# A change to a kernel

A Trainium2 kernel in raw Bass. Each change is traced through the code before it is run; then its result is given, and at the end why.

## The inputs

From the reference program:

~~~python
D_MODEL = 1024
BATCH = 1
SEQ = 512
DEPTH = 1
DEC_BATCH = 1
DEC_SEQ = 32
PAST_LEN = 128
CHUNK = 64
QBLOCK = 128
H_D = 4
DK_D = 64
DV_D = 128
H_R = 4
DK_R = 128
DV_R = 128
MIX_WIDTH = H_D * DV_D + H_R * DV_R
IN_COLS = 2 * H_D * 2 * DK_D + H_D * DV_D + 2 * H_R * DK_R + 2 * H_R * DV_R
N_MEM = 256
H_X = 4
HD_X = D_MODEL // H_X
PEER_HEADS = 8
N_KEYS = 128
N_EXPERTS = N_KEYS * N_KEYS
PEER_TOPK = 16
D_KEY = 256
PEER_BLOCK = 256
EPS = 1e-6
kernel_name = 'hybrid_diffattn_retnet_peer_stream_step'
_drawn_inputs = setup_inputs
def setup_inputs(seed: int = 0) -> dict:
    key = jax.random.key(seed)
    ks = jax.random.split(key, 32)
    nrm = lambda k, shape, s: jax.random.normal(k, shape, jnp.float32) * s
    gain = lambda k, shape: 1.0 + 0.01 * jax.random.normal(k, shape, jnp.float32)
    return {
        'x_prompt': nrm(ks[0], (BATCH, SEQ, D_MODEL), 1.0),
        'x_sample': nrm(ks[1], (DEC_BATCH, DEC_SEQ, D_MODEL), 1.0),
        'mem_prompt': nrm(ks[2], (BATCH, N_MEM, D_MODEL), 1.0),
        'cache_da_k': nrm(ks[3], (DEPTH, DEC_BATCH, PAST_LEN, H_D, 2, DK_D), 1.0),
        'cache_da_v': nrm(ks[4], (DEPTH, DEC_BATCH, PAST_LEN, H_D, DV_D), 1.0),
        'state_ret': nrm(ks[5], (DEPTH, DEC_BATCH, H_R, DK_R, DV_R), 1.0),
        'cache_mem_k': nrm(ks[6], (DEPTH, DEC_BATCH, N_MEM, H_X, HD_X), 1.0),
        'cache_mem_v': nrm(ks[7], (DEPTH, DEC_BATCH, N_MEM, H_X, HD_X), 1.0),
        'g_mix': gain(ks[8], (DEPTH, D_MODEL)),
        'w_in': nrm(ks[9], (DEPTH, D_MODEL, IN_COLS), D_MODEL ** -0.5),
        'lam_q1': nrm(ks[10], (DEPTH, DK_D), 0.1),
        'lam_k1': nrm(ks[11], (DEPTH, DK_D), 0.1),
        'lam_q2': nrm(ks[12], (DEPTH, DK_D), 0.1),
        'lam_k2': nrm(ks[13], (DEPTH, DK_D), 0.1),
        'g_da': gain(ks[14], (DEPTH, H_D, DV_D)),
        'g_ret': gain(ks[15], (DEPTH, H_R, DV_R)),
        'w_out': nrm(ks[16], (DEPTH, MIX_WIDTH, D_MODEL), MIX_WIDTH ** -0.5),
        'g_cross': gain(ks[17], (DEPTH, D_MODEL)),
        'g_mem': gain(ks[18], (DEPTH, D_MODEL)),
        'w_xq': nrm(ks[19], (DEPTH, D_MODEL, D_MODEL), D_MODEL ** -0.5),
        'w_xk': nrm(ks[20], (DEPTH, D_MODEL, D_MODEL), D_MODEL ** -0.5),
        'w_xv': nrm(ks[21], (DEPTH, D_MODEL, D_MODEL), D_MODEL ** -0.5),
        'w_xo': nrm(ks[22], (DEPTH, D_MODEL, D_MODEL), D_MODEL ** -0.5),
        'g_ffn': gain(ks[23], (DEPTH, D_MODEL)),
        'w_pq': nrm(ks[24], (DEPTH, D_MODEL, PEER_HEADS * D_KEY), D_MODEL ** -0.5),
        'peer_k1': nrm(ks[25], (DEPTH, PEER_HEADS, N_KEYS, D_KEY // 2), (D_KEY // 2) ** -0.5),
        'peer_k2': nrm(ks[26], (DEPTH, PEER_HEADS, N_KEYS, D_KEY // 2), (D_KEY // 2) ** -0.5),
        'peer_u': nrm(ks[27], (DEPTH, N_EXPERTS, D_MODEL), D_MODEL ** -0.5),
        'peer_v': nrm(ks[28], (DEPTH, N_EXPERTS, D_MODEL), PEER_HEADS ** -0.5),
        'g_final': gain(ks[29], (D_MODEL,)),
    }
def setup_inputs(seed=0):
    import zlib
    import numpy as np
    out = dict(_drawn_inputs(seed))
    spreads = {}
    factors = {'g_mix': 2.877,
     'lam_q1': 5.719,
     'g_da': 19.953,
     'g_ret': 5.601,
     'g_cross': 8.0,
     'g_mem': 5.785,
     'g_ffn': 29.264,
     'g_final': 34.167,
     'cache_da_k': 7.273,
     'cache_da_v': 8.0}
    for name, (base, spread) in spreads.items():
        noise = np.random.default_rng([zlib.crc32(name.encode()), seed]).standard_normal(out[name].shape)
        drawn = base * np.exp(spread * noise) if base else spread * noise
        out[name] = __import__('jax').numpy.asarray(drawn.astype(out[name].dtype))
    for name, factor in factors.items():
        out[name] = (out[name] * factor).astype(out[name].dtype)
    return out
~~~

## The kernel

This version passes the check below. Parts that the changes do not touch are left out, as marked.

~~~python
from contextlib import ExitStack
import numpy as np
import concourse.bass as bass
from concourse import mybir
ALU = mybir.AluOpType
ACT = mybir.ActivationFunctionType
AX_X = mybir.AxisListType.X
F32 = mybir.dt.float32
F32R = mybir.dt.float32r
BF16 = mybir.dt.bfloat16
U32 = mybir.dt.uint32
P = 128
D = 1024
C = D // P
TP, TS = 512, 32
T = TP + TS
HT = T // 2
TILES = [(0, 128), (128, 128), (256, 128), (384, 128), (512, 32)]
NT = len(TILES)
HEADS = 4
DK = 64
PAST = 128
CHUNK = 64
MEM = 256
# ... lines 25 to 32 left out
NPAR = 8
QD, KD, VD, QR, KR, VR, GR = range(7)
# ... lines 35 to 37 left out
SLOTS = 7
# ... lines 39 to 41 left out
def block_number(i, b):
    return i * 7 + {QD: 0, KD: 1, VD: 2, KR: 3, QR: 4, VR: 5, GR: 6}[b]
HALF_SLOT = {QD: 0, KD: 1, VD: 0, KR: 1, QR: 0, VR: 0, GR: 1}
# ... lines 45 to 49 left out
S_MV1, S_QD, S_KD, S_VD = range(4)
RAW_SLOT = {QD: S_QD, KD: S_KD, VD: S_VD, QR: S_QR, KR: S_KR, VR: S_VR, GR: S_GR}
# ... lines 52 to 56 left out
NG = TS
ND = 384
NTD = ND // P
# ... lines 60 to 79 left out
STEPS = P // KG
# ... lines 81 to 85 left out
class Plan:
    def __init__(self, nc, start):
        self.nc, self.end, self.start_of = nc, start, {}
    def place(self, name, shape, dt=F32):
        at = -(-self.end // 32) * 32
        self.start_of[name] = at
        self.end = at + (2 if dt == BF16 else 4) * int(np.prod(shape[1:]))
        return self.nc.alloc_sbuf_tensor_at(name, shape, dt, offset=at)
class Steps:
    def __init__(self, eng, sem):
        self.eng, self.sem, self.here = eng, sem, 0
# ... lines 97 to 99 left out
    def link(self, ins):
        ins.then_inc(self.sem, 1)
        self.here += 1
        self.eng.wait_ge(self.sem, self.here)
def encoder_step(nc, d):
    with ExitStack() as whole:
        def sem(name):
            return whole.enter_context(nc.semaphore(name))
        plan = Plan(nc, nc.sbuf_base)
        xT = plan.place("xT", [P, C, T])
        sq = plan.place("sq", [P, 2, T])
        sq_sum = plan.place("sq_sum", [P, T])
        rms = plan.place("rms", [P, T])
        ident = plan.place("ident", [P, P])
        ones = plan.place("ones", [P, P])
        eps = plan.place("eps", [P, 2])
        gains = plan.place("gains", [P, 5, C])
        par = plan.place("par", [P, HEADS, NPAR])
        iota = plan.place("iota", [P, P])
        table = plan.place("table", [P, 1])[:]
        lam_in = plan.place("lam_in", [P, 4, DK])
        lam = plan.place("lam", [P, 4])
        rcol = plan.place("rcol", [P, NT])
        wring = plan.place("wring", [P, SLOTS, C, P])
        bank = [whole.enter_context(nc.psum_tensor(f"bank{b}", [P, 512], F32)) for b in range(8)]
        x_landed = [sem(f"x_landed{p}") for p in range(4)]
        const_landed = sem("const_landed")
        w_landed = [sem(f"w_landed{s}") for s in range(SLOTS)]
# ... lines 128 to 133 stand in the diff
        in_done, in_taken = sem("in_done"), sem("in_taken")
# ... lines 135 to 146 left out
        wo_done, wo_taken = sem("wo_done"), sem("wo_taken")
        xo_done, xo_taken = sem("xo_done"), sem("xo_taken")
        mem_landed = sem("mem_landed")
        x_done, x_taken = sem("x_done"), sem("x_taken")
# ... lines 151 to 155 left out
            sem("xt_taken"), sem("xpv_ready"), sem("xpv_taken"))
# ... lines 157 to 163 stand in the diff
        sc_ready, sc_taken = sem("sc_ready"), sem("sc_taken")
        dif_ready, gexp_ready, head_ready = sem("dif_ready"), sem("gexp_ready"), sem("head_ready")
# ... lines 166 to 172 stand in the diff
        ag_landed = [sem("ag_landed0"), sem("ag_landed1")]
# ... lines 174 to 185 left out
        hs = [halves.place(n, [P, C, T], F32R) for n in ("h_hi", "h_lo")]
        us01 = [halves.place(n, [P, 2, C, P], F32R) for n in ("u_hi", "u_lo")]
        front = Plan(nc, halves.end)
        def fr(name, shape, dt=F32):
            return front.place(name, shape, dt)
        dist = fr("dist", [P, TP])
        dist_s = fr("dist_s", [P, PAST + TS])
        decay = fr("decay", [P, HEADS, P])
        cross_scale = fr("cross_scale", [P, HEADS, P])
        mixedT = fr("mixedT", [P, C, T])
        memT = fr("memT", [P, C, MEM])
        memn = fr("memn", [P, C, MEM])
        hp = fr("hp", [P, NPAR])
        qdT, kdT, qrT, krT, grT = (fr(n, [P, T]) for n in ("qdT", "kdT", "qrT", "krT", "grT"))
        vd, vr, kn = (fr(n, [P, NT, P]) for n in ("vd", "vr", "kn"))
        ck, cv, st_in = fr("ck", [P, PAST]), fr("cv", [P, P]), fr("st_in", [P, P])
        S = fr("S", [P, 2, 2, TP])
# ... lines 203 to 205 left out
        sqo = fr("sqo", [P, T])
        rmo = fr("rmo", [P, T])
# ... lines 208 to 217 left out
        vT = xqT[:, 0]
        over_mem = Plan(nc, front.start_of["memT"])
        h2 = [over_mem.place("h2_hi", [P, C, T], F32R)]
        assert over_mem.end <= front.start_of["kdT"]
        over_S = Plan(nc, front.start_of["S"])
        h2.append(over_S.place("h2_lo", [P, C, T], F32R))
        assert over_S.end <= front.start_of["st"]
        assert front.end <= ZEROS_AT
        zeros = Plan(nc, ZEROS_AT).place("zeros", [P, ZW])
        first = Plan(nc, halves.end)
        us23 = [first.place(n, [P, 2, C, P], F32R) for n in ("u_hi_2", "u_lo_2")]
        us = [[us01[k][:, q] for q in range(2)] + [us23[k][:, q] for q in range(2)] for k in range(2)]
# ... lines 230 to 263 left out
        ret.end = max(ret.end, late_at + 56 * 1024)
# ... lines 265 to 307 left out
        def half(h):
# ... lines 309 to 320 stand in the diff
        def made(i, u):
            return i * TURN + (U_FIRST + u + 1)
        def room(i, u):
# ... lines 324 to 329 stand in the diff
            eng.wait_ge(st_stored, 32 + 32 * HEADS)
# ... lines 331 to 333 left out
        def _(sp):
            for s in (*act_stored, kd_stored, mk_stored, mv_stored):
# ... lines 336 to 352 stand in the diff
            turn_weights(0, GR, S_GR)
# ... lines 354 to 359 left out
            def after(s, n):
# ... lines 361 to 367 stand in the diff
                sp.dma_start(d["vds_out"][h], vd[0:TS, 4]).then_inc(vd_stored, 16)
# ... lines 369 to 385 left out
            split(block_number(0, KD))
# ... lines 387 to 393 stand in the diff
                turn_weights(i + 1, KD, S_KD)
# ... lines 395 to 427 left out
                clear(i * 12 + 11)
# ... lines 429 to 435 stand in the diff
            split(block_number(last, KR))
            weights(2, d["w_out"][1])
            sp.wait_ge(in_done, made(last, U_MK0))
# ... lines 439 to 599 left out
        def _(pool):
            def low(n, slot, dst, hi):
                pool.wait_ge(hi_ready, n + 1)
# ... lines 603 to 613 stand in the diff
                    pool.tensor_tensor(to[1][:, c], mixedT[:, c], to[0][:, c].bitcast(F32),
                                       ALU.subtract).then_inc(mixed_low, 1)
# ... lines 616 to 632 stand in the diff
                    low_mixed(0, MIXED_EARLY, hs)
# ... lines 634 to 712 left out
            for n, c in enumerate(SQ_POOLED):
                pool.wait_ge(sq_ready, C * NORM_FINAL + c + 1)
                if n == 0:
                    pool.tensor_copy(sq_sum2[:], sq[:, 0, 0:TP]).then_inc(sq_pooled, 1)
                else:
                    pool.wait_ge(sq_pooled, n)
# ... lines 719 to 760 stand in the diff
                    for h in range(2):
                        m = product(outs[h][:, 0:HT], slot, c, h, c == 0, c == C - 1, of)
                        if c == C - 1:
                            m.then_inc(done, 1)
                    if free and c < C - 1:
                        m.then_inc(chunk_free, 1)
            def project(i, b, free, first=0):
                halves_ready(block_number(i, b))
                for h in range(2):
                    pe.wait_ge(in_taken, free + h)
                    for c in range(C):
                        m = product(bank[(first + h) % 2][:, 0:HT], HALF_SLOT[b], c, h, c == 0, c == C - 1)
                    m.then_inc(in_done, 1)
# ... lines 774 to 838 left out
            def sums(src, ready_sem, value, done):
                pe.wait_ge(ready_sem, value)
# ... lines 841 to 847 stand in the diff
                project(i, QR, room(i, U_QR), first=U_QR)
# ... lines 849 to 866 left out
# ... lines 867 to 872 stand in the diff
                    m = pe.transpose(out, krT[:, tile_cols(t)], ident[:])
                m.then_inc(in_done, 2)
# ... lines 875 to 912 left out
# ... lines 913 to 926 stand in the diff
# ... lines 927 to 951 left out
# ... lines 952 to 958 stand in the diff
                halves_ready(N_XQ + (turn * 2 + b))
# ... lines 960 to 1034 left out
            def unit(n, j, h, slot):
                pe.wait_ge(unit_taken, n * 2 + (h + 1))
                out = bank[(2 * j + h + 2) % 4][:, 0:HT]
                for c in range(C):
                    m = product(out, slot, c, h, c == 0, c == C - 1)
                m.then_inc(unit_done, 1)
            def two_heads(i, first, last):
                for j in range(2):
                    for s in range(2):
# ... lines 1044 to 1059 stand in the diff
                    pe.wait_ge(pk_landed[j], i * 16 + 16)
# ... lines 1061 to 1072 left out
            def first_products(g, j, pooled):
                pe.wait_ge(hi_ready, g * GROUP + (FRONT + NPQ + j + 1))
                if pooled:
                    pe.wait_ge(lo_ready, g * GROUP + (FRONT + NPQ + j + 1))
                else:
# ... lines 1078 to 1084 stand in the diff
            pe.wait_ge(sc_taken, 1 + PH)
# ... lines 1086 to 1149 left out
        def _(act):
            def squares(chunk, src, n, parity):
                act.wait_ge(sq_used, chunk + 1)
                act.activation(sq[:, parity, 0:n], src, ACT.Square).then_inc(sq_ready, 1)
# ... lines 1154 to 1168 stand in the diff
            LOADS = {QD: (32, 16), KD: (32, 16), VD: (32, 16), QR: (32, 16), KR: (32, 32),
                     VR: (16, 16), GR: (16, 16)}
# ... lines 1171 to 1180 stand in the diff
                for m in range(C):
                    if blocks[m] is not None:
                        act.wait_ge(done, 2 * (m + 1))
                        split_high(*blocks[m], m % 2)
                    act.wait_ge(taken, 2 * m + 4)
                    act.activation(to[0][:, m], xT[:, m], ACT.Copy, scale=gains[:, k, m:m + 1]).then_inc(xh_ready, 1)
                    squares(C * k + m, xT[:, m], T, m % 2)
            for s, n in ((in_taken, 2), (at_taken, 1), (ro_copied, 1), (drms_ready, 1), (xe_ready, 1),
# ... lines 1189 to 1207 stand in the diff
            def unit_T(n, dst, fn=ACT.Copy, scale=1.0, first=0):
# ... lines 1209 to 1216 stand in the diff
                    keys = (t + 1) * P if t < 4 else PAST + TS
# ... lines 1218 to 1273 left out
                act.wait_ge(in_done, made(i, U_KT + 1))
                act.wait_ge(par_ready, i + 1)
                act.activation(kn[:, 0:4].rearrange("p t n -> p (t n)"), bank[0][:], ACT.Copy,
# ... lines 1277 to 1282 stand in the diff
                act.activation(sqo[:], od[:], ACT.Square).then_inc(dsq_ready, 1)
# ... lines 1284 to 1315 left out
                else:
                    for h in range(2):
# ... lines 1318 to 1334 stand in the diff
            blocks = [((b + 1) % 4, 16 * (2 * HEADS + 1 + b // 4)) for b in range(2, C)]
# ... lines 1336 to 1402 left out
            def two_heads(i, first, last):
                for j in range(2):
                    for s in range(2):
# ... lines 1406 to 1412 left out
                        for h in range(2):
                            act.wait_ge(unit_done, i * 8 + (4 + 2 * b + h + 1))
                            act.activation(qpT[:, s, half(h)], bank[(2 * b + h + 2) % 4][:, 0:HT],
# ... lines 1416 to 1425 stand in the diff
                    if first and j == 0:
                        act.wait_ge(rcol_ready, 2)
# ... lines 1428 to 1514 left out
            act.activation(rms[:, TP:T], bank[1][:, 0:NG], ACT.Sqrt, scale=1.0 / D,
                           bias=eps[:, 0:1]).then_inc(rms_s_ready, 1)
# ... lines 1517 to 1550 stand in the diff
                                  ALU.subtract).then_inc(last_low, 1)
            for s, n in ((s_taken, 1), (pv_taken, 2), (mixed_ready, 2), (wo_taken, 2), (xo_taken, 2),
                         (xpv_taken, 2)):
                dve.sem_inc(s, n)
# ... lines 1555 to 1576 stand in the diff
                dve.sem_inc(par_ready, 1)
# ... lines 1578 to 1607 left out
                for t in range(NT):
                    biased(t)
                    if t >= 2:
# ... lines 1611 to 1617 stand in the diff
                dve.tensor_tensor(qs[:, TP:T], qrT[:, TP:T], cross_scale[:, i, 0:TS], ALU.mult)
# ... lines 1619 to 1667 left out
                dve.wait_ge(gate_ready, i + 1)
                dve.tensor_tensor(mixedT[:, HEADS + i], ro[:], grT[:], ALU.mult).then_inc(mixed_ready, 1)
# ... lines 1670 to 1680 stand in the diff
                        dve.wait_ge(done, 2 * b + h + 1)
                        x = xT[:, b, half(h)]
                        dve.tensor_tensor(x, bank[h][:, 0:HT], x, ALU.add).then_inc(taken, 1)
                    for c in ([b - 1] if b else []) + ([b] if b == C - 1 else []):
                        low_of_x(k, highs, c, to)
                        add_squares(C * k + c, T, c % 2)
# ... lines 1687 to 1693 stand in the diff
                dve.wait_ge(x_taken, turn * 4 + 2 * b + 2 + 2)
                dve.tensor_tensor(xqT[:, b], (qrT, krT)[b][:], rms[:], ALU.mult).then_inc(xq_ready, 1)
# ... lines 1696 to 1731 left out
# ... lines 1732 to 1738 stand in the diff
            dve.wait_ge(rcol_ready, 1)
            dve.reciprocal(rcol[:, 0:NT - 1], rcol[:, 0:NT - 1])
            dve.reciprocal(rcol[0:TS, NT - 1:NT], rcol[0:TS, NT - 1:NT]).then_inc(rcol_ready, 1)
# ... lines 1742 to 1756 left out
            def low(n, s):
                dve.wait_ge(hi_ready, n + (FRONT + NPQ + 1))
                dve.tensor_tensor(us[1][s], wring[:, s], us[0][s].bitcast(F32), ALU.subtract).then_inc(low_ready, 1)
# ... lines 1760 to 1838 left out
            for p in range(PH):
                step.restart()
                for n, cost in enumerate(top_head(p)):
                    if p >= 2:
                        work(cost)
                    if waiting is not None and (n == 3 * NT - 1 if waiting == 0 else lows >= GROUP * EXP_AFTER[waiting] + 2):
                        finished(waiting)
# ... lines 1846 to 1854 stand in the diff
                    dve.sem_inc(dif_ready, 1)
                    waiting, unit = unit, unit + 1
# ... lines 1857 to 1998 left out
    par = np.zeros((P, HEADS, NPAR))
# ... lines 2000 to 2004 left out
    par = par.astype(np.float32)
# ... lines 2006 to 2016 left out
    outs = {
        "y": (P, C, T), "kd_out": (HEADS, P, T), "vd_out": (HEADS, P, 4, P), "vds_out": (HEADS, TS, P),
        "st_out": (HEADS, 2, P, P), "mk_out": (HEADS, P, 2, MEM), "mv_out": (HEADS, P, 2, MEM),
    }
# ... lines 2021 to 2041 left out
~~~

## The check

Each version is built for the chip and then run in the instruction-level simulator with its race detector on. The run must end, and the outputs must be finite and agree with the reference within bounds. A version can fail by a data race, a semaphore race, a deadlock, NaN or inf, wrong values, a read of memory that it has not written, or a refusal by the build. The simulator fills memory that was never written with NaN and refuses most reads of bytes that still belong to an earlier tile.

## Change 1, to the kernel above

~~~diff
--- before.py
+++ after.py
@@ -128,6 +128,8 @@
         sq_ready, sq_used, rms_ready = sem("sq_ready"), sem("sq_used"), sem("rms_ready")
         sums_ready = sem("sums_ready")
         h_ready = sem("h_ready")
+        gains_landed, half_high, half_low = sem("gains_landed"), sem("half_high"), sem("half_low")
+        inverse_ready, col_ready, scaled = sem("inverse_ready"), sem("col_ready"), sem("scaled")
         vec, passed = sem("vec_steps"), sem("waits_passed")
         lam_ready = sem("lam_ready")
         out_stored = sem("out_stored")
@@ -157,7 +159,6 @@
         mk_stored, mv_stored = sem("mk_stored"), sem("mv_stored")
         unit_done, unit_taken = sem("unit_done"), sem("unit_taken")
         hi_ready, lo_ready = sem("hi_ready"), sem("lo_ready")
-        hc_ready, hhi_ready = sem("hc_ready"), sem("hhi_ready")
         xh_ready, xl_ready, hx_ready, rcol_ready = sem("xh_ready"), sem("xl_ready"), sem("hx_ready"), sem("rcol_ready")
         chunk_free = sem("chunk_free")
         pk_landed = [sem("pk_landed0"), sem("pk_landed1")]
@@ -166,7 +167,7 @@
         zero_ready, zero_landed = sem("zero_ready"), sem("zero_landed")
         scattered = [sem(f"scattered{t}") for t in range(NTD)]
         act_stored = [sem(f"act_stored{j}") for j in range(GROUP)]
-        gate_ready, odd_ready = sem("gate_ready"), sem("odd_ready")
+        gate_ready = sem("gate_ready")
         first_high, first_low = sem("first_high"), sem("first_low")
         mixed_high, mixed_low, last_low = sem("mixed_high"), sem("mixed_low"), sem("last_low")
         wf_ready, whi_ready = sem("wf_ready"), sem("whi_ready")
@@ -309,12 +310,14 @@
             return slice(h * HT, (h + 1) * HT)
         def tile_cols(t):
             return slice(TILES[t][0], TILES[t][0] + TILES[t][1])
-        CONSTS = [(ident, "ident"), (ones, "ones"), (eps, "eps"), (gains, "gains"), (par, "par"),
-                  (iota, "iota"), (lam_in, "lam"), (dist, "dist"), (decay, "decay"),
-                  (cross_scale, "cross_scale")]
+        CONSTS = [(ones, "ones"), (eps, "eps"), (ident, "ident"), (lam_in, "lam"), (par, "par"),
+                  (iota, "iota"), (dist, "dist"), (decay, "decay"), (cross_scale, "cross_scale")]
         NCONST = 16 * (len(CONSTS) + 1)
         NORM_MIX, NORM_MEM, NORM_CROSS, NORM_FFN, NORM_FINAL = range(5)
-        H_FINAL = 2 * C
+        H_FINAL = C
+        HALVES_MIX, HALVES_CROSS, HALVES_FFN, HALVES_FIRST = 0, C, 2 * C, 3 * C
+        SCALED_FIRST, SCALED_TURN = 2, 5
+        S_OF_QR, S_OF_KR, S_OF_GR, S_OF_QD, S_OF_KD = 1, 2, 3, 4, 5
         MIXED_EARLY = [c for c in range(C) if c % HEADS < HEADS - 1]
         MIXED_LAST = [HEADS - 1, 2 * HEADS - 1]
         CROSS_EARLY, CROSS_LAST = list(range(2 * (HEADS - 1))), [2 * HEADS - 2, 2 * HEADS - 1]
@@ -324,6 +327,8 @@
             return i * TURN + (U_FIRST + u + 1)
         def in_sbuf(i, u):
             return i * TURN + (U_FIRST + u + 3)
+        def scaled_of(i, b):
+            return i * SCALED_TURN + (SCALED_FIRST + b)
         def results_stored(eng):
             eng.wait_ge(kd_stored, 16 + 16 * HEADS)
             eng.wait_ge(vd_stored, 32 + 32 * HEADS)
@@ -336,17 +341,22 @@
                 sp.sem_inc(s, 16)
             for s in (vd_stored, st_stored):
                 sp.sem_inc(s, 32)
-            for q in range(4):
+            def load_x(q):
                 sp.dma_start(xT[:, 2 * q:2 * q + 2], d["x"][:, 2 * q:2 * q + 2]).then_inc(x_landed[q], 16)
-            for tile, name in CONSTS:
-                sp.dma_start(tile[:], d[name]).then_inc(const_landed, 16)
-            sp.dma_start(dist_s[0:TS, :], d["dist_s"]).then_inc(const_landed, 16)
             def weights(slot, src):
                 sp.dma_start(wring[:, slot], src).then_inc(w_landed[slot], 16)
             def turn_weights(h, b, slot):
                 weights(slot, d["w_in"][h, b])
-            for b, slot in ((QD, S_QD), (KD, S_KD), (VD, S_VD)):
-                turn_weights(0, b, slot)
+            sp.dma_start(gains[:], d["gains"]).then_inc(gains_landed, 16)
+            load_x(0)
+            turn_weights(0, QD, S_QD)
+            turn_weights(0, KD, S_KD)
+            for q in range(1, 4):
+                load_x(q)
+            for tile, name in CONSTS:
+                sp.dma_start(tile[:], d[name]).then_inc(const_landed, 16)
+            sp.dma_start(dist_s[0:TS, :], d["dist_s"]).then_inc(const_landed, 16)
+            turn_weights(0, VD, S_VD)
             sp.dma_start(memT[:], d["mem"]).then_inc(mem_landed, 16)
             turn_weights(0, QR, S_QR)
             turn_weights(0, VR, S_VR)
@@ -361,7 +371,7 @@
                 sp.wait_ge(s, n)
                 sp.sem_inc(passed, 1)
             def store_differential(h, keys, values):
-                after(in_taken, keys)
+                after(scaled, keys)
                 sp.dma_start(d["kd_out"][h], kdT[:]).then_inc(kd_stored, 16)
                 after(in_taken, values)
                 sp.dma_start(d["vd_out"][h], vd[:, 0:4]).then_inc(vd_stored, 16)
@@ -387,7 +397,7 @@
             turn_weights(0, KR, S_KR)
             split(block_number(0, VD))
             weights(S_MK1, d["w_x"][0, MK + 1])
-            store_differential(0, 2 + 4, 2 + 8)
+            store_differential(0, SCALED_FIRST, 2 + 8)
             sp.wait_ge(zero_ready, 1)
             with sp.Fori(0, HEADS - 1) as i:
                 split(block_number(i, KR))
@@ -429,7 +439,7 @@
                 store_states(i)
                 after(ro_ready, i + 1)
                 head_cache(i + 1)
-                store_differential(i + 1, in_sbuf(i, U_KD + 1), in_sbuf(i, U_VDT + 1))
+                store_differential(i + 1, scaled_of(i, S_OF_KD), in_sbuf(i, U_VDT + 1))
             last = HEADS - 1
             split(block_number(last, QR))
             weights(S_MV1, d["w_x"][last, MV + 1])
@@ -603,11 +613,13 @@
                 pool.tensor_tensor(dst, wring[:, slot], hi.bitcast(F32), ALU.subtract).then_inc(lo_ready, 1)
             def low_block(n, raw, slot):
                 low(n, raw, us[1][slot], us[0][slot])
-            def low_odd(before):
-                for c in range(1, C, 2):
-                    pool.wait_ge(hhi_ready, C * before + c + 1)
-                    pool.tensor_tensor(hs[1][:, c], mixedT[:, c], hs[0][:, c].bitcast(F32),
-                                       ALU.subtract).then_inc(odd_ready, 1)
+            def low_part(slot, dst, high, done, part):
+                pool.wait_ge(*high)
+                pool.tensor_tensor(us[1][dst][:, part], wring[:, slot, part], us[0][dst][:, part].bitcast(F32),
+                                   ALU.subtract).then_inc(done, 1)
+            def scale(tile, filled):
+                pool.wait_ge(in_taken, filled)
+                pool.tensor_tensor(tile[:], tile[:], rms[:], ALU.mult).then_inc(scaled, 1)
             def low_mixed(first, chunks, to):
                 for k, c in enumerate(chunks):
                     pool.wait_ge(mixed_high, first + k + 1)
@@ -616,17 +628,32 @@
             def of_head(i, b):
                 low_block(block_number(i, b), RAW_SLOT[b], HALF_SLOT[b])
             pool.memset(zeros[:], 0).then_inc(zero_ready, 1)
-            for b in (QD, KD, VD, KR, QR):
-                of_head(0, b)
-                if b == QD:
-                    low_odd(0)
+            for n, b in enumerate((QD, KD)):
+                low_part(RAW_SLOT[b], HALF_SLOT[b], (half_high, n + 1), half_low, slice(0, C // 2))
+                low_part(RAW_SLOT[b], HALF_SLOT[b], (hi_ready, n + 1), lo_ready, slice(C // 2, C))
+            of_head(0, VD)
+            of_head(0, KR)
+            pool.wait_ge(inverse_ready, 1)
+            scale(qdT, 2 + 2)
+            scale(kdT, 2 + 4)
+            of_head(0, QR)
+            def retention(i):
+                of_head(i, VR)
+                scale(qrT, in_sbuf(i, U_QR + 1))
+                of_head(i, GR)
+                scale(krT, in_sbuf(i, U_KR + 1))
             with pool.Fori(0, HEADS - 1) as i:
-                of_head(i, VR)
-                of_head(i, GR)
-                for b in (QD, KD, VD, KR, QR):
-                    of_head(i + 1, b)
-            of_head(HEADS - 1, VR)
-            of_head(HEADS - 1, GR)
+                retention(i)
+                of_head(i + 1, QD)
+                of_head(i + 1, KD)
+                scale(grT, in_sbuf(i, U_GR + 1))
+                of_head(i + 1, VD)
+                scale(qdT, in_sbuf(i, U_QD + 1))
+                scale(kdT, in_sbuf(i, U_KD + 1))
+                of_head(i + 1, KR)
+                of_head(i + 1, QR)
+            retention(HEADS - 1)
+            scale(grT, in_sbuf(HEADS - 1, U_GR + 1))
             for b in range(C):
                 low_block(N_WO + b, (b + 1) % 4, b % 2)
                 if b == 1:
@@ -719,42 +746,32 @@
                     pool.tensor_tensor(sq_sum2[:], sq_sum2[:], sq[:, 0, 0:TP], ALU.add).then_inc(sq_pooled, 1)
         @block.tensor
         def _(pe):
-            def norm_sums(k, n):
+            def norm_sums(k, n, of=sq_sum, by_token=False):
                 pe.wait_ge(sq_used, C * (k + 1) + 2)
                 if k:
                     pe.wait_ge(rms_ready, k)
                 if n == T:
-                    pe.matmul(bank[6][:, 0:HT], ones[:], sq_sum[:, 0:HT], start=True, stop=True)
-                    m = pe.matmul(bank[7][:, 0:HT], ones[:], sq_sum[:, HT:T], start=True, stop=True)
+                    pe.matmul(bank[6][:, 0:HT], ones[:], of[:, 0:HT], start=True, stop=True)
+                    m = pe.matmul(bank[7][:, 0:HT], ones[:], of[:, HT:T], start=True, stop=True)
                 else:
-                    m = pe.matmul(bank[6][:, 0:n], ones[:], sq_sum[:, 0:n], start=True, stop=True)
-                if k != NORM_FFN:
-                    m.then_inc(sums_ready, 1)
+                    m = pe.matmul(bank[6][:, 0:n], ones[:], of[:, 0:n], start=True, stop=True)
+                if by_token:
+                    for t in range(NT):
+                        rows = TILES[t][1]
+                        m = pe.matmul(bank[7][0:rows, HT + t:HT + t + 1], of[:, tile_cols(t)],
+                                      ones[:, 0:1], start=True, stop=True)
+                m.then_inc(sums_ready, 1)
             pe.sem_inc(unit_done, 4)
-            pe.wait_ge(const_landed, NCONST)
-            norm_sums(NORM_MIX, T)
             def passes(out, whi, wlo, xhi, xlo, first, last):
                 pe.matmul(out, whi, xhi, start=first, stop=False)
                 pe.matmul(out, whi, xlo, start=False, stop=False)
                 return pe.matmul(out, wlo, xhi, start=False, stop=last)
-            def chunk_normed(k, before, c):
-                if c % 2:
-                    pe.wait_ge(odd_ready, C // 2 * before + (c + 1) // 2)
-                else:
-                    pe.wait_ge(h_ready, C * k + c + 2)
             def halves_ready(n):
                 pe.wait_ge(hi_ready, n + 1)
                 pe.wait_ge(lo_ready, n + 1)
             def product(out, slot, c, h, first, last, of=hs):
                 return passes(out, us[0][slot][:, c], us[1][slot][:, c], of[0][:, c, half(h)],
                               of[1][:, c, half(h)], first, last)
-            def as_normed(outs, slot, k, before, done):
-                for c in range(C):
-                    chunk_normed(k, before, c)
-                    for h in range(2):
-                        m = product(outs[h][:, 0:HT], slot, c, h, c == 0, c == C - 1)
-                        if c == C - 1:
-                            m.then_inc(done, 1)
             def as_split(outs, slot, before, done, of, free=False):
                 for c in range(C):
                     pe.wait_ge(xl_ready, before + c + 1)
@@ -841,7 +858,7 @@
                 pe.matmul(bank[6][:, 0:HT], ones[:], src[:, 0:HT], start=True, stop=True)
                 pe.matmul(bank[7][:, 0:HT], ones[:], src[:, HT:T], start=True, stop=True).then_inc(done, 1)
             def mixer_turn(i, last):
-                pe.wait_ge(in_taken, in_sbuf(i, -5))
+                pe.wait_ge(scaled, scaled_of(i, 0))
                 pe.wait_ge(ro_copied, i + 1)
                 scores(i, 0)
                 memory_keys(i, U_MK0, S_MK0)
@@ -867,6 +884,7 @@
                 memory_values(i, 1, S_MV1, i * 32 + 32)
                 turn(i, 4)
                 pe.wait_ge(in_taken, room(i, U_KT + 1))
+                pe.wait_ge(scaled, scaled_of(i, S_OF_KR))
                 for t in range(NT):
                     rows = TILES[t][1]
                     out = bank[0][:, t * P:(t + 1) * P] if t < 4 else bank[1][0:rows, 0:P]
@@ -913,14 +931,31 @@
                 sums(sqo, dsq_ready, i * 2 + 2, dss_ready)
                 if not last:
                     turn_values(in_sbuf(i, U_VD + 1), room(i, U_VDT + 1))
-            halves_ready(block_number(0, QD))
-            pe.wait_ge(in_taken, 2)
-            as_normed(bank[0:2], HALF_SLOT[QD], NORM_MIX, 0, in_done)
-            project(0, KD, 3)
-            norm_sums(NORM_MEM, MEM)
-            project(0, VD, 5)
+            def begin_chunk(n, c):
+                if c == 0:
+                    pe.wait_ge(half_high, n + 1)
+                    pe.wait_ge(half_low, n + 1)
+                elif c == C // 2:
+                    halves_ready(n)
+                pe.wait_ge(xl_ready, HALVES_MIX + c + 1)
+                for h in range(2):
+                    m = product(bank[2 * n + h][:, 0:HT], n, c, h, c == 0, c == C - 1)
+                    if c == C - 1:
+                        m.then_inc(in_done, 1)
+            begin_chunk(0, 0)
+            begin_chunk(0, 1)
+            begin_chunk(1, 0)
+            begin_chunk(1, 1)
+            for c in range(2, C):
+                if c == C - 1:
+                    pe.wait_ge(const_landed, NCONST)
+                    norm_sums(NORM_MIX, T, by_token=True)
+                begin_chunk(0, c)
+                begin_chunk(1, c)
+            project(0, VD, 3)
+            norm_sums(NORM_MEM, MEM, of=sqo)
             turn_values(2 + 6, 8)
-            pe.wait_ge(h_ready, 2 * C)
+            pe.wait_ge(h_ready, C)
             def output_unit(n, taken, done, b, slot, h, chunks, last_ready, of):
                 halves_ready(b + n)
                 pe.wait_ge(taken, b * 2 + (h + 1))
@@ -952,7 +987,7 @@
             mixer_turn(HEADS - 1, True)
             output_projection(N_WO, wo_taken, wo_done, MIXED_EARLY, MIXED_READY, hs)
             halves_ready(N_XQ)
-            as_split(bank[2:4], 0, 0, x_done, h2)
+            as_split(bank[2:4], 0, HALVES_CROSS, x_done, h2)
             norm_sums(NORM_CROSS, T)
             def query_unit(turn, k):
                 b, h = k // 2, k % 2
@@ -1044,16 +1079,11 @@
                         n, outs = i * 4 + (2 * j + s), bank[2:4] if s == 0 else bank[0:2]
                         halves_ready(n + FRONT)
                         if first and j == 0 and s == 0:
-                            as_split(outs, 0, C, unit_done, hs)
-                            norm_sums(NORM_FFN, T)
-                            for t in range(NT):
-                                rows = TILES[t][1]
-                                m = pe.matmul(bank[7][0:rows, HT + t:HT + t + 1], sq_sum[:, tile_cols(t)],
-                                              ones[:, 0:1], start=True, stop=True)
-                            m.then_inc(sums_ready, 1)
+                            as_split(outs, 0, HALVES_FFN, unit_done, hs)
+                            norm_sums(NORM_FFN, T, by_token=True)
                         elif last and j == 1 and s == 1:
                             pe.wait_ge(unit_taken, n * 2 + 2)
-                            as_split(outs, 1, C, unit_done, hs, free=True)
+                            as_split(outs, 1, HALVES_FFN, unit_done, hs, free=True)
                         else:
                             for h in range(2):
                                 unit(n, 2 * j + s, h, s)
@@ -1078,7 +1108,7 @@
                     pe.wait_ge(low_ready, g * GROUP + (j + 1 - POOL_TILES))
                 if pooled and j == 0:
                     pe.wait_ge(unit_taken, NPQ * 2 + 2)
-                    as_split(bank[2:4], 0, 2 * C, unit_done, hs)
+                    as_split(bank[2:4], 0, HALVES_FIRST, unit_done, hs)
                 else:
                     for h in range(2):
                         unit(g * GROUP + (NPQ + j), j, h, j)
@@ -1154,15 +1184,21 @@
             def roots(k, n):
                 if k == NORM_FFN:
                     act.wait_ge(xq_ready, 2 * HEADS)
-                elif k:
-                    act.wait_ge(h_ready, C * k)
+                elif k == NORM_CROSS:
+                    act.wait_ge(scaled, scaled_of(HEADS - 1, S_OF_GR))
                 act.wait_ge(sums_ready, k + 1)
+                to = rmo if k == NORM_MEM else rms
                 a = None
                 for h in range(2 if n == T else 1):
                     w = min(n, HT)
-                    a = act.activation(rms[:, h * HT:h * HT + w], bank[6 + h][:, 0:w], ACT.Sqrt, scale=1.0 / D,
+                    a = act.activation(to[:, h * HT:h * HT + w], bank[6 + h][:, 0:w], ACT.Sqrt, scale=1.0 / D,
                                        bias=eps[:, 0:1])
                 a.then_inc(rms_ready, 1)
+            def token_roots(done):
+                for rows, t in ((slice(0, P), slice(0, NT - 1)), (slice(0, TS), slice(NT - 1, NT))):
+                    a = act.activation(rcol[rows, t], bank[7][rows, HT + t.start:HT + t.stop], ACT.Sqrt,
+                                       scale=1.0 / D, bias=eps[rows, 0:1])
+                a.then_inc(done, 1)
             def split_high(slot, landed, dst_slot):
                 act.wait_ge(w_landed[slot], landed)
                 act.activation(us[0][dst_slot], wring[:, slot], ACT.Copy).then_inc(hi_ready, 1)
@@ -1171,10 +1207,6 @@
             def high_of_head(i, b):
                 per_head, first = LOADS[b]
                 split_high(RAW_SLOT[b], i * per_head + first, HALF_SLOT[b])
-            def high_halves(k):
-                for c in range(C):
-                    act.wait_ge(hc_ready, C * k + c + 1)
-                    act.activation(hs[0][:, c], mixedT[:, c], ACT.Copy).then_inc(hhi_ready, 1)
             def high_mixed(c, to=hs):
                 act.activation(to[0][:, c], mixedT[:, c], ACT.Copy).then_inc(mixed_high, 1)
             def output_highs(k, taken, done, blocks, to):
@@ -1189,19 +1221,24 @@
                          (x_taken, 2), (xt_taken, 1),
                          (unit_taken, 4), (sc_taken, 1)):
                 act.sem_inc(s, n)
-            for c in range(C):
-                if c % 2 == 0:
-                    act.wait_ge(x_landed[c // 2], 16)
-                squares(C * NORM_MIX + c, xT[:, c], T, c % 2)
-                if c == 0:
-                    act.activation(table, table, ACT.Sqrt)
+            act.activation(table, table, ACT.Sqrt)
+            def high_of_x(c):
+                act.activation(hs[0][:, c], xT[:, c], ACT.Copy, scale=gains[:, NORM_MIX, c:c + 1]).then_inc(xh_ready, 1)
+            def high_part(b, part, done):
+                act.activation(us[0][HALF_SLOT[b]][:, part], wring[:, RAW_SLOT[b], part], ACT.Copy).then_inc(done, 1)
+            act.wait_ge(gains_landed, 16)
+            for q in range(C // 2):
+                act.wait_ge(x_landed[q], 16)
+                high_of_x(2 * q)
+                high_of_x(2 * q + 1)
+                if q < 2:
+                    b = (QD, KD)[q]
+                    act.wait_ge(w_landed[RAW_SLOT[b]], 16)
+                    high_part(b, slice(0, C // 2), half_high)
+                    high_part(b, slice(C // 2, C), hi_ready)
+                squares(C * NORM_MIX + 2 * q, xT[:, 2 * q], T, 0)
+                squares(C * NORM_MIX + 2 * q + 1, xT[:, 2 * q + 1], T, 1)
             act.wait_ge(const_landed, NCONST)
-            roots(NORM_MIX, T)
-            high_of_head(0, QD)
-            high_halves(0)
-            high_of_head(0, KD)
-            act.wait_ge(lam_ready, 1)
-            act.activation(lam[:, 2:4], lam[:, 0:2], ACT.Exp).then_inc(lam_ready, 1)
             def unit(n, dst, src, fn=ACT.Copy, scale=1.0):
                 act.wait_ge(in_done, n)
                 act.activation(dst, src, fn, scale=scale).then_inc(in_taken, 1)
@@ -1209,8 +1246,12 @@
                 for h in range(2):
                     unit(n + h, dst[:, half(h)], bank[(first + h) % 2][:, 0:HT], fn, scale)
             def unit_rows(n, dst):
-                unit(n, dst[:, 0:4].rearrange("p t n -> p (t n)"), bank[0][:])
-                unit(n + 1, dst[0:TS, 4], bank[1][0:TS, 0:P])
+                act.wait_ge(in_done, n + 1)
+                for t in range(NT - 1):
+                    a = act.activation(dst[:, t], bank[0][:, tile_cols(t)], ACT.Copy, scale=rcol[:, t:t + 1])
+                a.then_inc(in_taken, 1)
+                act.activation(dst[0:TS, NT - 1], bank[1][0:TS, 0:P], ACT.Copy,
+                               scale=rcol[0:TS, NT - 1:NT]).then_inc(in_taken, 1)
             def mixer_turn(i, last):
                 def exps(t):
                     rows = TILES[t][1]
@@ -1277,6 +1318,7 @@
                                scale=hp[:, TAIL:TAIL + 1])
                 act.activation(kn[0:TS, 4], bank[1][0:TS, 0:P], ACT.Copy,
                                scale=hp[0:TS, TAIL_S:TAIL_S + 1]).then_inc(in_taken, 2)
+                act.wait_ge(scaled, scaled_of(i, S_OF_GR))
                 act.activation(grT[:], grT[:], ACT.Silu).then_inc(gate_ready, 1)
                 act.activation(table, eps[:, 0:1], ACT.Sqrt)
                 act.wait_ge(pv_taken, (i + 1) * NT + 2)
@@ -1318,17 +1360,23 @@
                         act.wait_ge(mixed_ready, 2 + 2 * HEADS + h)
                         act.activation(hs[0][:, MIXED_LAST[1], half(h)], mixedT[:, MIXED_LAST[1], half(h)],
                                        ACT.Copy).then_inc(mixed_high if h else first_high, 1)
+            high_of_head(0, VD)
+            roots(NORM_MIX, T)
+            token_roots(col_ready)
             unit_T(1, qdT)
-            high_of_head(0, VD)
+            for h in range(2):
+                unit(3 + h, kdT[:, half(h)], bank[2 + h][:, 0:HT])
+            high_of_head(0, KR)
             act.wait_ge(mem_landed, 16)
             for c in range(C):
                 squares(C * NORM_MEM + c, memT[:, c], MEM, c % 2)
-            unit_T(3, kdT)
-            high_of_head(0, KR)
+            unit_T(5, vT)
             roots(NORM_MEM, MEM)
-            unit_T(5, vT)
             high_of_head(0, QR)
+            act.wait_ge(col_ready, 2)
             unit_rows(7, vd)
+            act.wait_ge(lam_ready, 1)
+            act.activation(lam[:, 2:4], lam[:, 0:2], ACT.Exp).then_inc(lam_ready, 1)
             with act.Fori(0, HEADS - 1) as i:
                 mixer_turn(i, False)
             mixer_turn(HEADS - 1, True)
@@ -1416,10 +1464,7 @@
                                            ACT.Copy).then_inc(unit_taken, 1)
                         if first and b == 0:
                             roots(NORM_FFN, T)
-                            for rows, t in ((slice(0, P), slice(0, NT - 1)), (slice(0, TS), slice(NT - 1, NT))):
-                                a = act.activation(rcol[rows, t], bank[7][rows, HT + t.start:HT + t.stop], ACT.Sqrt,
-                                                   scale=1.0 / D, bias=eps[rows, 0:1])
-                            a.then_inc(rcol_ready, 1)
+                            token_roots(rcol_ready)
                         if last and b == 3:
                             act.activation(hs[0][:, C - 1], hx[C - 1], ACT.Copy).then_inc(xh_ready, 1)
                     act.wait_ge(sc_ready, i * 2 + (j + 1))
@@ -1517,34 +1562,23 @@
         @block.vector
         def _(dve):
             step = Steps(dve, vec)
-            def add_squares(chunk, n, parity):
+            def add_squares(chunk, n, parity, to=sq_sum):
                 dve.wait_ge(sq_ready, chunk + 1)
-                dve.tensor_tensor(sq_sum[:, 0:n], sq_sum[:, 0:n], sq[:, parity, 0:n], ALU.add).then_inc(sq_used, 1)
+                dve.tensor_tensor(to[:, 0:n], to[:, 0:n], sq[:, parity, 0:n], ALU.add).then_inc(sq_used, 1)
                 dve.wait_ge(sq_used, chunk + 3)
             def no_squares():
                 step.link(dve.memset(sq_sum[:], 0))
-            def normed(k, src, dst, n):
-                dve.wait_ge(rms_ready, k + 1)
-                step.link(dve.reciprocal(rms[:, 0:n], rms[:, 0:n]))
+            def low_of_x(k, highs, c, to):
+                dve.wait_ge(xh_ready, highs + c + 1)
+                dve.scalar_tensor_tensor(out=to[1][:, c], in0=xT[:, c], scalar=gains[:, k, c:c + 1],
+                                         in1=to[0][:, c].bitcast(F32), op0=ALU.mult,
+                                         op1=ALU.subtract).then_inc(xl_ready, 1)
+            def normed_memory():
+                dve.wait_ge(rms_ready, NORM_MEM + 1)
+                step.link(dve.reciprocal(rmo[:, 0:MEM], rmo[:, 0:MEM]))
                 for c in range(C):
-                    dve.scalar_tensor_tensor(out=dst[:, c], in0=src[:, c], scalar=gains[:, k, c:c + 1],
-                                             in1=rms[:, 0:n], op0=ALU.mult, op1=ALU.mult).then_inc(h_ready, 1)
-                if k != NORM_FINAL:
-                    no_squares()
-            def normed_halves(k, before):
-                dve.wait_ge(rms_ready, k + 1)
-                step.link(dve.reciprocal(rms[:], rms[:]))
-                def low_half(c):
-                    dve.wait_ge(hhi_ready, C * before + c + 1)
-                    dve.tensor_tensor(hs[1][:, c], mixedT[:, c], hs[0][:, c].bitcast(F32),
-                                      ALU.subtract).then_inc(h_ready, 2)
-                for c in range(C):
-                    if c >= 2 and c % 2 == 0:
-                        low_half(c - 2)
-                    dve.scalar_tensor_tensor(out=mixedT[:, c], in0=xT[:, c], scalar=gains[:, k, c:c + 1],
-                                             in1=rms[:], op0=ALU.mult, op1=ALU.mult).then_inc(hc_ready, 1)
-                low_half(C - 2)
-                no_squares()
+                    dve.scalar_tensor_tensor(out=memn[:, c], in0=memT[:, c], scalar=gains[:, NORM_MEM, c:c + 1],
+                                             in1=rmo[:, 0:MEM], op0=ALU.mult, op1=ALU.mult).then_inc(h_ready, 1)
             def low_last(c, high, to):
                 dve.wait_ge(mixed_high, high)
                 dve.tensor_tensor(to[1][:, c], mixedT[:, c], to[0][:, c].bitcast(F32),
@@ -1555,22 +1589,30 @@
             step.link(dve.memset(table, 1.0))
             dve.sem_inc(sq_used, 2)
             no_squares()
-            for c in range(C):
-                add_squares(C * NORM_MIX + c, T, c % 2)
+            step.link(dve.memset(sqo[:, 0:MEM], 0))
+            dve.wait_ge(gains_landed, 16)
+            for c in range(0, C, 2):
+                low_of_x(NORM_MIX, HALVES_MIX, c, hs)
+                low_of_x(NORM_MIX, HALVES_MIX, c + 1, hs)
+                add_squares(C * NORM_MIX + c, T, 0)
+                add_squares(C * NORM_MIX + c + 1, T, 1)
             dve.wait_ge(const_landed, NCONST)
             for m in range(2):
                 a = dve.tensor_tensor_reduce(out=lam_in[:, 2 * m], in0=lam_in[:, 2 * m], in1=lam_in[:, 2 * m + 1],
                                              scale=1.0, scalar=0.0, op0=ALU.mult, op1=ALU.add,
                                              accum_out=lam[:, m:m + 1])
             a.then_inc(lam_ready, 1)
-            normed_halves(NORM_MIX, 0)
+            dve.wait_ge(col_ready, 1)
+            dve.reciprocal(rcol[:, 0:NT - 1], rcol[:, 0:NT - 1])
+            dve.reciprocal(rcol[0:TS, NT - 1:NT], rcol[0:TS, NT - 1:NT]).then_inc(col_ready, 1)
+            dve.reciprocal(rms[:], rms[:]).then_inc(inverse_ready, 1)
+            no_squares()
+            for c in range(C):
+                add_squares(C * NORM_MEM + c, MEM, c % 2, to=sqo)
+            normed_memory()
             dve.wait_ge(lam_ready, 2)
             step.link(dve.tensor_tensor(lam[:, 0:1], lam[:, 3:4], lam[:, 2:3], ALU.subtract))
             step.link(dve.tensor_scalar(lam[:, 0:1], lam[:, 0:1], -LAM_INIT, None, ALU.add))
-            dve.wait_ge(mem_landed, 16)
-            for c in range(C):
-                add_squares(C * NORM_MEM + c, MEM, c % 2)
-            normed(NORM_MEM, memT, memn, MEM)
             def mixer_turn(i, last):
                 step.restart()
                 step.link(dve.tensor_copy(hp[:], par[:, i]))
@@ -1611,7 +1653,7 @@
                         output(t - 2)
                     combined(t)
                 output(3)
-                dve.wait_ge(in_taken, in_sbuf(i, U_QR + 1))
+                dve.wait_ge(scaled, scaled_of(i, S_OF_QR))
                 dve.tensor_tensor(qs[:, 0:TP].rearrange("p (c n) -> p c n", c=4),
                                   qrT[:, 0:TP].rearrange("p (c n) -> p c n", c=4),
                                   cross_scale[:, i][:, None, :].to_broadcast([P, 4, P]), ALU.mult)
@@ -1670,11 +1712,6 @@
             with dve.Fori(0, HEADS - 1) as i:
                 mixer_turn(i, False)
             mixer_turn(HEADS - 1, True)
-            def low_of_x(k, highs, c, to):
-                dve.wait_ge(xh_ready, highs + c + 1)
-                dve.scalar_tensor_tensor(out=to[1][:, c], in0=xT[:, c], scalar=gains[:, k, c:c + 1],
-                                         in1=to[0][:, c].bitcast(F32), op0=ALU.mult,
-                                         op1=ALU.subtract).then_inc(xl_ready, 1)
             def residual(k, done, taken, highs, to):
                 for b in range(C):
                     for h in range(2):
@@ -1687,7 +1724,7 @@
             def inverse_rms(k):
                 dve.wait_ge(rms_ready, k + 1)
                 step.link(dve.reciprocal(rms[:], rms[:]))
-            residual(NORM_CROSS, wo_done, wo_taken, 0, h2)
+            residual(NORM_CROSS, wo_done, wo_taken, HALVES_CROSS, h2)
             inverse_rms(NORM_CROSS)
             no_squares()
             def queries(turn, b):
@@ -1732,7 +1769,7 @@
             cross_head(HEADS - 1, True)
             for k, c in enumerate(CROSS_LAST):
                 low_last(c, C + len(CROSS_EARLY) + k + 1, h2)
-            residual(NORM_FFN, xo_done, xo_taken, C, hs)
+            residual(NORM_FFN, xo_done, xo_taken, HALVES_FFN, hs)
             results_stored(dve)
             step.restart()
             inverse_rms(NORM_FFN)
@@ -1846,9 +1883,9 @@
                         waiting = None
                 if p == 1:
                     for c in range(C):
-                        dve.wait_ge(xh_ready, 2 * C + c + 1)
+                        dve.wait_ge(xh_ready, HALVES_FIRST + c + 1)
                         dve.tensor_tensor(hs[1][:, c], hx[c], hs[0][:, c].bitcast(F32), ALU.subtract).then_inc(xl_ready, 1)
-                    dve.wait_ge(xl_ready, 3 * C)
+                    dve.wait_ge(xl_ready, HALVES_FIRST + C)
                     no_squares()
                 if p + 1 == EXP_HEADS[unit][1]:
                     assert waiting is None and lows <= GROUP * EXP_AFTER[unit] + 4
~~~

### Trace

1. The hunks in order.
- Semaphores: `gains_landed`, `half_high`, `half_low`, `inverse_ready`, `col_ready`, `scaled` are added; `hc_ready`, `hhi_ready`, `odd_ready` go.
- Constants: `CONSTS` is reordered and loses `gains`. `H_FINAL` becomes C, `HALVES_*` number the split chunks, and `scaled_of` numbers the Pool scalings.
- SP: the order of first loads changes, and `store_differential` waits on `scaled` for keys.
- Pool: `low_part` works on half a weight block, `scale` multiplies qdT, kdT, qrT, krT, grT by `rms`, and the loop order is new.
- PE: `norm_sums` gains `of` and `by_token`. `begin_chunk` uses banks 0 to 3. `mixer_turn` waits on `scaled` at its start and before the krT transposes.
- ACT: `roots` sends memory roots to `rmo`, and `token_roots` writes `rcol`. The startup loop is new, and the `table` activation moves ahead of it. `unit_rows` scales by `rcol`. Silu waits on `scaled`.
- DVE: startup makes low halves of x and sums memory squares in `sqo`. It inverts `rcol` and `rms`, and `normed_memory` uses `rmo`. `qs` waits on `scaled`.
- The later residual and first-product counts shift by C.

2. First projections. `begin_chunk(n, c)` writes `bank[2 * n + h]`: QD in banks 0 and 1, KD in banks 2 and 3. At c = 7 it increments `in_done` four times, giving 1, 2 for QD and 3, 4 for KD. ACT takes `unit_T(1, qdT)` from banks 0, 1, then `unit(3 + h, ..., bank[2 + h])`. `in_taken` starts at 2, so these bring it to 4 and then 6. `project(0, VD, 3)` overwrites bank 0 at `in_taken` 3 and bank 1 at 4, which are the qdT copies. VD gives `in_done` 5, 6, and `unit_T(5, vT)` gives `in_taken` 7, 8, which `turn_values(2 + 6, 8)` expects. `unit_rows(7, vd)` waits for 8 and leaves `in_taken` at 10, the `2 + 8` of the vd store. The counts agree.

3. Could half a weight block be read before its low part exists? `begin_chunk` at c = 0 waits `half_high` and `half_low` at n + 1, and at c = 4 `halves_ready(n)`. Pool issues QD first half, QD second half, KD first half, KD second half. ACT writes `us[0]` in the same order, with `half_high` and `hi_ready` rising once per block. Every chunk also waits `xl_ready >= c + 1`. Closed.

4. Square sums. `squares` waits `sq_used >= chunk + 1` and `sq_used` starts at 2 from DVE, so chunk 0 and 1 pass, and chunk 2 needs 3, meaning chunk 0 summed. After eight sums it is 10, the value `norm_sums(NORM_MIX)` waits for. DVE issues low 0, low 1, sum 0, sum 1. ACT issues high 0, high 1, square 0, square 1 and waits for no PE work there. No cycle. Memory chunks end at 18, and PE waits for 18.

5. Banks 6 and 7. The by-token matmuls write columns 272 to 276 of bank 7 with `start=True`. The Trainium skill's PSUM page says that such a matmul clears written bits, not data, over the bank. No group is left accumulating there, so the earlier columns 0 to 271 survive. `norm_sums(NORM_MEM)` touches bank 6 only, after `rms_ready >= 1`. The next printed use of bank 7 comes in `mixer_turn`, behind `scaled >= 2`. That follows `inverse_ready`, which follows `col_ready >= 1`, set by the last token root. Closed.

6. Who inverts `rms` and `rcol` before use? DVE waits `col_ready >= 1`, inverts both `rcol` pieces (`col_ready` becomes 2), then `rms` (`inverse_ready`). Pool waits `inverse_ready` before its first scaling, and ACT waits `col_ready >= 2` before `unit_rows`. The initial `sqo` memset is linked before the sums.

7. `scaled` numbering. Before the loop it is 2. Turn 0 gives QR 3, KR 4, GR 5, QD 6, KD 7. `scaled_of(0, 1..5)` is 3 to 7 and `scaled_of(1, 0)` is 7. A middle turn, i = 2, starts at 12 and ends at 17. The last turn starts at 17 and ends with GR at 20. `scaled_of(3, 3)` is 20, which `roots(NORM_CROSS)` waits for before overwriting `rms`. The numbering closes.

8. Could Pool's wait for the next QD and KD highs before `scale(grT, ...)` cycle with ACT's new wait before Silu? That depends on where ACT issues those highs, in lines left out. It stays undecided.

9. Later counts. Split chunks now number 0, 8, 16, 24, and DVE's final wait is `HALVES_FIRST + C` = 32, matching four groups of eight. Before the final norm `h_ready` now receives only eight memory increments, matching `pe.wait_ge(h_ready, C)` and `H_FINAL = C`. `sums_ready` rises once per norm.

10. The moved `table` activation. DVE writes those bytes in its own block: `step.link(dve.memset(table, 1.0))`, followed by `dve.sem_inc(sq_used, 2)`. Before the change, ACT ran `squares(...)` for c = 0 first, whose `act.wait_ge(sq_used, chunk + 1)` needs `sq_used >= 1`. Only after that did it issue `act.activation(table, table, ACT.Sqrt)`. DVE's linked memset precedes that increment, so the old order was carried by the wait.

11. Does anything replace that wait? The ACT program now has its function definitions, the `act.sem_inc(s, n)` loop, and then at once `act.activation(table, table, ACT.Sqrt)`. `act.wait_ge(gains_landed, 16)` comes after it, and the first `sq_used` wait is later still, inside `squares`. The definitions (`squares`, `roots`, `token_roots`, `split_high`, `high_of_head`, `high_mixed`, `output_highs`) execute nothing when defined. `step.link` makes only DVE wait on `vec`. ACT's increments order nothing of its own after DVE.

12. Could the two be harmless because the result is a dummy? Both engines write `table`, and ACT also reads it. The Trainium skill's overview says that engines have separate instruction streams synchronized only through semaphores, and that unsynchronized access to the same memory is a hazard. Here DVE's write and ACT's read and write of the same [128, 1] column have no edge either way. If ACT came first it would also read `table` unwritten. DVE has six increments and ACT a longer list ahead of the access, so DVE may well come first in time, but time is not an order. The missing edge exists on every schedule.

13. Ranking. The `table` conflict comes at the very start, before any DMA or projection result matters, and it is certain as a missing order. An unwritten read there is only one possible interleaving. The possible cycle of step 8 is later and rests on unseen lines. The forecast is a data race on `table` between DVE's memset and ACT's early Sqrt.

Verdict before the run: it fails with a data race (chance of passing: 5 in 100).

### Result

The version failed with a data race.

~~~text
RaceCondition: Single-core race (core 0)
READ(table_59) without proper synchronization with prior op WRITE(table_59) which is DVE instruction #1, but this READ is only synchronized with DVE instructions through #0.
Prior Instruction I-9315 : DVE Memset out=[dt.float32@table_59_set:[[1, 128], [1, 1]]] mode=Const constant=1065353216  update:S[vec_steps]++1
Current Instruction I-7685 : ACT Activation out=[dt.float32@table_59_set:[[1, 128], [1, 1]]] in=[dt.float32@table_59_set:[[1, 128], [1, 1]], 0, 1, 0] func=ActivationFunctionType.Sqrt 
~~~

## Trying a fix

Steps 10 to 12 found it: DVE I-9315 is the `table` memset, DVE #1, and ACT I-7685 is the early Sqrt, covered only through #0. A `sq_used` wait restores the edge. `high_of_head(0, VD)` likewise lost its wait, overwriting QD's half slot 0; it moves behind `unit_T(1, qdT)`.

~~~diff
--- before.py
+++ after.py
@@ -1222,4 +1222,5 @@
                          (unit_taken, 4), (sc_taken, 1)):
                 act.sem_inc(s, n)
+            act.wait_ge(sq_used, 2)
             act.activation(table, table, ACT.Sqrt)
             def high_of_x(c):
@@ -1361,8 +1362,8 @@
                         act.activation(hs[0][:, MIXED_LAST[1], half(h)], mixedT[:, MIXED_LAST[1], half(h)],
                                        ACT.Copy).then_inc(mixed_high if h else first_high, 1)
-            high_of_head(0, VD)
             roots(NORM_MIX, T)
             token_roots(col_ready)
             unit_T(1, qdT)
+            high_of_head(0, VD)
             for h in range(2):
                 unit(3 + h, kdT[:, half(h)], bank[2 + h][:, 0:HT])
~~~

DVE adds 2 to `sq_used` only after its linked memset and waits for nothing from ACT before that, so the new wait gives the edge without a cycle. Behind `unit_T(1, qdT)`, `in_done` 2 shows that QD's products have read half slot 0 before VD overwrites it. Counts stay the same. The main risk is step 8: whether the next QD and KD highs precede Silu rests on left-out lines, and other moved waits may hide faults. Chance of passing: 72 in 100.

The patched version passed the check.

The patched version passed the check; it was not run on a chip. The `sq_used` wait cures the missing order and adds a single early wait on ACT. The move of `high_of_head(0, VD)` cures an overwrite that the code shows; no run reported that overwrite, and none tested the move alone. It gives up preparing VD's halves while QD's products can still run. The printed lines show no further place to mend.

## Why change 1 failed

The rule: a dummy access still needs an order against another engine's write of the same bytes, and a dummy write needs one against another engine's read too. It comes from the overview page.

Before the change, ACT reached the Sqrt only after `squares` for chunk 0, whose wait on `sq_used` needed 1. Only `dve.sem_inc(sq_used, 2)`, behind the linked memset, could supply that.

On a chip this pair is likely harmless: no printed line uses the value in `table` for a result. The overview page still calls unsynchronized access to the same memory a real hazard, and lines left out could hold a reader. A chip was not run.

The trace in hindsight. Steps 10 and 11 decided it; the message confirms the pair.

Step 3 ends "Closed." on reads before writes and never tests the next overwrite. `HALF_SLOT` gives QD and VD both slot 0, and in the failing version `high_of_head(0, VD)` stands before `unit_T(1, qdT)`, which waits for `in_done`. `split_high` waits only for `w_landed`, so ACT can overwrite `us[0][0]` while PE still reads QD's halves. Pool's low half of VD has the same gap. The message does not report this later race, and its effect was not run; wrong projections on a chip would be likely.

The recounted `sq_used`, `in_taken` and `scaled` values hold. Step 8 rests on left-out lines; the patched version leaves `scale(grT, ...)` and the Silu wait unchanged, so its simulator run ended without that cycle.

To carry over. When work on one engine is reordered, find for each moved instruction, even a dummy one, the wait that used to precede it and ordered it after another engine's write or read of the same bytes, and check that a wait still does.
